# A change to a kernel

A Trainium2 kernel in raw Bass. Each change is traced through the code before it is run; then its result is given, and at the end why.

## The inputs

From the reference program:

~~~python
D_MODEL = 1024
BATCH = 1
SEQ = 512
DEPTH = 2
DEC_BATCH = 8
DEC_SEQ = 4
PAST_LEN = 256
PAGE_SIZE = 128
N_MIXERS = 2
N_ATTN_LAYERS = (DEPTH + 1) // 2
N_SSD_LAYERS = DEPTH // 2
DILATED_GROUPS = ((128, 1), (512, 4), (2048, 16))
ATTN_Q_HEADS = 16
ATTN_KV_HEADS = 4
HEAD_DIM = 128
ATTN_WIDTH = ATTN_Q_HEADS * HEAD_DIM
ATTN_KV_WIDTH = ATTN_KV_HEADS * HEAD_DIM
ATTN_SPLITS = [ATTN_WIDTH] * 3 + [ATTN_KV_WIDTH] * 3 + [ATTN_KV_WIDTH] * 3 + [ATTN_WIDTH]
ATTN_IN_DIM = sum(ATTN_SPLITS)
ROPE_THETA = 10000.0
SSD_D_INNER = 2 * D_MODEL
SSD_HEAD_DIM = 64
SSD_HEADS = SSD_D_INNER // SSD_HEAD_DIM
SSD_GROUPS = 4
SSD_HEADS_PER_GROUP = SSD_HEADS // SSD_GROUPS
SSD_STATE = 128
SSD_CONV = 4
SSD_CHUNK = 128
SSD_CONV_DIM = SSD_D_INNER + 2 * SSD_GROUPS * SSD_STATE
SSD_SPLITS = [SSD_D_INNER, SSD_CONV_DIM, SSD_HEADS]
SSD_IN_DIM = sum(SSD_SPLITS)
NORM_EPS = 1e-6
kernel_name = "hybrid_dilated_swa_mamba2_decoder_step"
_drawn_inputs = setup_inputs
def setup_inputs(seed: int = 0) -> dict:
    key = jax.random.key(seed)
    ks = jax.random.split(key, 20)
    f32 = jnp.float32
    def nrm(k, shape, scale):
        return scale * jax.random.normal(k, shape, f32)
    def kv_shape(win, batch, past):
        return (N_ATTN_LAYERS, batch, min(win, past), 2, ATTN_KV_HEADS, HEAD_DIM)
    dt0 = jnp.exp(jax.random.uniform(ks[15], (N_SSD_LAYERS, SSD_HEADS), f32,
                                     math.log(1e-3), math.log(1e-1)))
    return {
        "x_prompt": nrm(ks[0], (BATCH, SEQ, D_MODEL), 1.0),
        "x_sample": nrm(ks[1], (DEC_BATCH, DEC_SEQ, D_MODEL), 1.0),
        "cache_kv_w128": nrm(ks[2], kv_shape(DILATED_GROUPS[0][0], DEC_BATCH, PAST_LEN), 1.0),
        "cache_kv_w512": nrm(ks[3], kv_shape(DILATED_GROUPS[1][0], DEC_BATCH, PAST_LEN), 1.0),
        "cache_kv_w2048": nrm(ks[4], kv_shape(DILATED_GROUPS[2][0], DEC_BATCH, PAST_LEN), 1.0),
        "state_ssm": nrm(ks[5], (N_SSD_LAYERS, DEC_BATCH, SSD_HEADS, SSD_HEAD_DIM, SSD_STATE), 0.1),
        "state_conv": nrm(ks[6], (N_SSD_LAYERS, DEC_BATCH, SSD_CONV - 1, SSD_CONV_DIM), 1.0),
        "norm_pre": 1.0 + nrm(ks[7], (DEPTH, D_MODEL), 0.05),
        "norm_post": 1.0 + nrm(ks[8], (DEPTH, D_MODEL), 0.05),
        "attn_w_in": nrm(ks[9], (N_ATTN_LAYERS, D_MODEL, ATTN_IN_DIM), D_MODEL ** -0.5),
        "attn_w_out": nrm(ks[10], (N_ATTN_LAYERS, ATTN_WIDTH, D_MODEL), ATTN_WIDTH ** -0.5),
        "ssd_w_in": nrm(ks[11], (N_SSD_LAYERS, D_MODEL, SSD_IN_DIM), D_MODEL ** -0.5),
        "ssd_conv_w": nrm(ks[12], (N_SSD_LAYERS, SSD_CONV, SSD_CONV_DIM), SSD_CONV ** -0.5),
        "ssd_conv_b": nrm(ks[13], (N_SSD_LAYERS, SSD_CONV_DIM), 0.02),
        "ssd_dt_bias": dt0 + jnp.log(-jnp.expm1(-dt0)),
        "ssd_a_log": jnp.log(jax.random.uniform(ks[14], (N_SSD_LAYERS, SSD_HEADS), f32, 1.0, 16.0)),
        "ssd_d": 1.0 + nrm(ks[16], (N_SSD_LAYERS, SSD_HEADS), 0.1),
        "ssd_norm_w": 1.0 + nrm(ks[17], (N_SSD_LAYERS, SSD_D_INNER), 0.05),
        "ssd_w_out": nrm(ks[18], (N_SSD_LAYERS, SSD_D_INNER, D_MODEL), SSD_D_INNER ** -0.5),
    }
def setup_inputs(seed=0):
    import zlib
    import numpy as np
    out = dict(_drawn_inputs(seed))
    spreads = {}
    factors = {}
    for name, (base, spread) in spreads.items():
        noise = np.random.default_rng([zlib.crc32(name.encode()), seed]).standard_normal(out[name].shape)
        drawn = base * np.exp(spread * noise) if base else spread * noise
        out[name] = __import__('jax').numpy.asarray(drawn.astype(out[name].dtype))
    for name, factor in factors.items():
        out[name] = (out[name] * factor).astype(out[name].dtype)
    return out
~~~

## The kernel

This version passes the check below. Parts that the changes do not touch are left out, as marked.

~~~python
from contextlib import ExitStack
import numpy as np
import concourse.bass as bass
from concourse import mybir
F32 = mybir.dt.float32
F32R = mybir.dt.float32r
ALU = mybir.AluOpType
ACT = mybir.ActivationFunctionType
AX = mybir.AxisListType.X
P = 128
D = 1024
KD = D // P
SEQ = 512
NB, NT = 8, 4
# ... lines 15 to 22 left out
NH = 4
PAIR = 2
WINDOWS = ((128, 1), (512, 4), (2048, 16))
NW = len(WINDOWS)
# ... lines 27 to 33 left out
    def sb(self, name, shape, dt=F32):
        return self.ctx.enter_context(self.nc.sbuf_tensor(f"{self.tag}_{name}", shape, dt))
    def ps(self, name, shape, dt=F32):
        return self.ctx.enter_context(self.nc.psum_tensor(f"{self.tag}_{name}", shape, dt))
    def sem(self, name):
        return self.nc.alloc_semaphore(name=f"{self.tag}_{name}")
class Plan:
    def __init__(self, ahead, behind, tiles, banks, unbanked):
        self.ahead, self.behind, self.tiles, self.banks, self.unbanked = ahead, behind, tiles, banks, unbanked
# ... lines 43 to 52 left out
        self.plan, self.head, self.tail, self.base = plan, head, tail, base
# ... lines 54 to 82 left out
def norm_phase(nc, tag, xt, ident, ident_dram, uhi, ulo, pre, src, ring, w_dram, w_at):
    w, whi, wlo = ring
    with ExitStack() as ctx:
# ... lines 86 to 89 left out
        square = m.sb("square", [P, 2, D])
# ... lines 91 to 151 left out
        def _(dve):
            for step in range(TT + 2):
                if step < TT:
# ... lines 155 to 159 left out
                    dve.reciprocal(stats[0:n, i, 1:2], stats[0:n, i, 1:2]).then_inc(inv_ready, 1)
# ... lines 161 to 169 left out
                if step >= 2:
                    i, r = step - 2, ROWS[step - 2]
                    dve.wait_ge(hi_ready, i + 1)
                    dve.tensor_tensor(ulo[:, :, span[i]].rearrange("p (a k) c -> p a k c", a=2),
                                      turned[:, i % 2, :, 0:4 * r].rearrange("p a (k c) -> p a k c", k=4),
                                      uhi[:, :, span[i]].bitcast(F32).rearrange("p (a k) c -> p a k c", a=2),
                                      ALU.subtract).then_inc(lo_ready, 1)
def mix_phase(nc, tag, ring, w_out, part, y_held, y_dram, xt, x_src, ident, post, dst, uhi, ulo, pre=None, nxt=None):
    w, whi, wlo = ring
    with ExitStack() as ctx:
# ... lines 180 to 185 left out
        sums = m.sb("sums", [P, TT, KD])
        stats = m.sb("stats", [P, 6, TT])
        normed = m.sb("normed", [P, 2, D])
        square = m.sb("square", [P, D])
# ... lines 190 to 197 left out
        acc_ready, fm_ready, back_ready, rows_ready = (m.sem(n) for n in ("acc_ready", "fm_ready", "back_ready", "rows_ready"))
# ... lines 199 to 210 left out
        more = PAIR if nxt is not None else 0
# ... lines 212 to 235 left out
        def _(pe):
# ... lines 237 to 250 left out
            def turn(o):
                r = o % PAIR
                pe.wait_ge(fm_ready, o + 1)
                if o >= PAIR:
                    pe.wait_ge(rows_ready, o - 1)
                for i in range(TT):
                    last = pe.transpose(back[0:ROWS[i], r, i // (TT - 1), (i % (TT - 1)) * P:(i % (TT - 1) + 1) * P],
                                        fm[:, r, span[i]], ident[:, :])
                last.then_inc(back_ready, 1)
# ... lines 260 to 279 left out
        def _(act):
# ... lines 281 to 284 left out
            def square_rows(o):
                act.wait_ge(rows_ready, o + 1)
# ... lines 287 to 323 left out
        def _(dve):
            def add_part(o):
# ... lines 326 to 328 left out
                dve.tensor_tensor(two(fm[:, o % PAIR]), halves(acc[:, o % PAIR]), two(part[o]), ALU.add).then_inc(fm_ready, 1)
            def get_rows(o):
# ... lines 331 to 333 left out
                dve.tensor_copy(rows[0:NS, TT - 1, at], back[0:NS, r, 1, 0:P]).then_inc(rows_ready, 1)
# ... lines 335 to 338 left out
            dve.sem_inc(wlo_ready, PAIR)
            for n, k in enumerate(order):
                dve.wait_ge(yhi_ready, n + 1)
                dve.tensor_tensor(ulo[:, k, :], y[k], uhi[:, k, :].bitcast(F32), ALU.subtract).then_inc(ylo_ready, 1)
# ... lines 343 to 355 left out
            dve.tensor_copy(last_rows[0:NS, TT - 1, :], back[0:NS, 1, 1, 0:P]).then_inc(rows_ready, 1)
# ... lines 357 to 361 left out
            steps = 0
            def then(ins):
                nonlocal steps
                steps += 1
                ins.then_inc(stat_step, 1)
                dve.wait_ge(stat_step, steps)
# ... lines 368 to 370 left out
            dve.reciprocal(stats[:, 1, :], stats[:, 1, :]).then_inc(inv_ready, 1)
# ... lines 372 to 375 left out
            for step in range(TT + 3 if pre is not None else TT):
                if step < TT:
                    i, n = step, ROWS[step]
                    dve.scalar_tensor_tensor(out=xt[0:n, i, :], in0=rows[0:n, i, :], scalar=stats[0:n, 2, i:i + 1],
                                             in1=xt[0:n, i, :], op0=ALU.mult, op1=ALU.add).then_inc(h_ready, 1)
                if pre is None:
                    continue
                if 1 <= step <= TT:
# ... lines 384 to 386 left out
                    dve.reciprocal(stats[0:n, 4, i:i + 1], stats[0:n, 4, i:i + 1]).then_inc(inv_ready, 1)
# ... lines 388 to 396 left out
                if step >= 3:
                    i, r = step - 3, ROWS[step - 3]
                    dve.wait_ge(hi_ready, i + 1)
                    dve.tensor_tensor(ulo[:, :, span[i]].rearrange("p (a k) c -> p a k c", a=2),
                                      acc[:, i % 2, :, 0:4 * r].rearrange("p a (k c) -> p a k c", k=4),
                                      uhi[:, :, span[i]].bitcast(F32).rearrange("p (a k) c -> p a k c", a=2),
                                      ALU.subtract).then_inc(lo_ready, 1)
        @block.gpsimd
        def _(pool):
# ... lines 406 to 413 left out
            for o in range(KD, KD + more):
                pool.wait_ge(whi_ready, o - PAIR + 1)
                pool.tensor_tensor(wlo[:, o % PAIR], w[:, o % PAIR], whi[:, o % PAIR].bitcast(F32), ALU.subtract) \
                    .then_inc(next_low, 1)
TILES = NW * (2 + NH) + NH
CH = (P, P, P, 64)
CW = sum(CH)
# ... lines 421 to 426 stand in the diff
    w, j = divmod(t, 2 + NH)
    if j == 0:
# ... lines 429 to 431 left out
    return w * INNER + g * (NH * HD) + (j - 2) * HD
def attn_kind(t):
    if t >= NW * (2 + NH):
        return "G", t - NW * (2 + NH)
# ... lines 436 to 440 left out
SLOT = {(0, 0): 0, (0, 1): 1, (1, 0): 2, (2, 0): 3}
ATTN_AHEAD = {
# ... lines 443 to 452 left out
    10: [("S", 1, 1, 0), ("KT", 0, 0)],
    11: [("KT", 0, 1), ("S", 1, 2, 0)],
    12: [("S", 1, 3, 0)],
    13: [("KT", 0, 2)],
    14: [("KT", 0, 3)],
    15: [("V", 2), ("K", 2), ("X", 2), ("S", 2, 0, 0)],
# ... lines 459 to 471 stand in the diff
    3: [("PT", 2, 2, 0), ("PT", 3, 0, 0), ("PT", 3, 0, 1), ("PT", 3, 1, 0), ("PT", 3, 2, 0)],
}
SCORES = [item for t in range(TILES) for item in ATTN_AHEAD[t] if item[0] == "S"]
ATTN = Plan(ATTN_AHEAD, ATTN_BEHIND, TILES, 2, ("OS", "OT"))
def attention_phase(nc, uhi, ulo, ident, ring, part, yg, w_in_dram, w_out, tables, caches, y_dram, p_kv, s_kv):
    w, whi, wlo = ring
    plan = ATTN
    with ExitStack() as ctx:
# ... lines 480 to 484 left out
        q = m.sb("q", [P, NH, SEQ])
        qs = m.sb("qs", [P, NW, 4, NH, 8])
        k = m.sb("k", [P, SEQ])
# ... lines 488 to 490 left out
        k_rows = m.sb("k_rows", [P, 4, HD])
        new_rows = m.sb("new_rows", [NS, NW, 2, HD])
# ... lines 493 to 505 stand in the diff
        keys_t = m.sb("keys_t", [P, 4, CW])
        probs_s = m.sb("probs_s", [P, SW])
# ... lines 508 to 514 left out
        held_back = m.sem("held_back")
        consts_in = m.sem("consts_in")
# ... lines 517 to 527 left out
        top_ready = m.sem("top_ready")
# ... lines 529 to 539 left out
        s_inv = m.sem("s_inv")
        s_probs = m.sem("s_probs")
        s_turned = m.sem("s_turned")
# ... lines 543 to 549 stand in the diff
        scaled_ready = m.sem("scaled_ready")
        probs_t_ready = m.sem("probs_t_ready")
        head_done = m.sem("head_done")
# ... lines 553 to 562 left out
        def bank(st, item):
            return small[st.place(item)[0]]
        def filled(eng, st, item):
            b, ahead = st.place(item)
            eng.wait_ge(small_ready[b], ahead + 1)
        def free(eng, st, item):
            eng.sem_inc(small_free[st.place(item)[0]], 1)
        def strided(ap, w_, i):
            d = WINDOWS[w_][1]
            if d == 1:
                return ap[:, i * P:(i + 1) * P]
            if d == 4:
                return ap.rearrange("p (m r) -> p r m", r=4)[:, i, :]
            return ap.rearrange("p (m r) -> p r m", r=16)[:, 4 * i:4 * i + 4, :]
        def square(ap, w_):
            return ap.rearrange("p (r m) -> p r m", r=4) if WINDOWS[w_][1] == 16 else ap
        STORES = (6, 6, 12)
        @block.sync
        def _(sp):
# ... lines 582 to 587 left out
            def load_cache(g, s, kv, dst, signal):
                for c, (cache, rows) in enumerate(((0, slice(0, P)), (1, slice(0, P)), (1, slice(P, 2 * P)))):
                    src = caches[cache][0, 4 * s:4 * s + 4, rows, kv, bass.ds(g, 1), :]
                    sp.dma_start(dst[:, :, c, :], src.rearrange("n p g d -> p n (g d)")).then_inc(signal, 16)
                for t in range(NT):
                    src = caches[2][0, 4 * s:4 * s + 4, :, kv, bass.ds(g, 1), :] \
                        .rearrange("n (m r) g d -> r m n (g d)", r=16)[t]
                    sp.dma_start(dst[16 * t:16 * t + 16, :, 3, :], src).then_inc(signal, 16)
# ... lines 596 to 611 left out
            for t in range(PAIR):
                load_w(0, PAIR + t, t)
            sp.dma_start(cos[:, :], tables["cos"]).then_inc(consts_in, 16)
# ... lines 615 to 620 stand in the diff
                    if g is None and t + 2 * PAIR < KD + PAIR:
                        sp.wait_ge(wlo_ready, TILES * NG + t + PAIR + 1)
                        load_w(NG, t + 2 * PAIR, t % PAIR)
# ... lines 624 to 627 left out
                    if t == 4 and st.tail is not None and g is not None:
                        sp.wait_ge(yg_ready, (NH + 4) * (st.tail + 1))
# ... lines 630 to 668 left out
        def _(pe):
# ... lines 670 to 685 left out
            def turn(out, ins, one):
                return pe.matmul(out, ins, one, is_transpose=True, start=True, stop=True)
            def roped(g, t):
                pe.wait_ge(qk_ready, 2 * len(ROPED) * g + 2 * ROPED.index(t) + 2)
            def small_item(st, g, item):
# ... lines 691 to 717 left out
                elif what in ("SC", "SN"):
# ... lines 719 to 722 left out
                    for w_ in range(NW):
                        for ni in range(4):
                            pair = (4 * s + ni) // 2
                            if what == "SC":
                                at = (0, P, 3 * P)[w_]
                                cols = (P, 2 * P, 64)[w_]
                                rhs, o = keys_t[:, ni, at:at + cols], b[32 * ni:32 * ni + 32, at:at + cols]
                            else:
# ... lines 731 to 743 stand in the diff
                        last = turn(b[0:rows, c * P:(c + 1) * P], probs_s[:, c * P:c * P + rows], ident[:, :])
                elif what == "PN":
                    for w_ in range(NW):
                        last = turn(b[0:NS, w_ * P:(w_ + 1) * P],
# ... lines 748 to 759 stand in the diff
                    for j in range(len(UNITS[w_][u])):
                        last = turn(b[:, j * P:(j + 1) * P], probs[:, h, SLOT[w_, u], j * P:(j + 1) * P],
                                            ident[:, :])
# ... lines 763 to 777 left out
            def sample_turn(g, s):
                pe.wait_ge(s_copied, 2 * g + s + 1)
                turn(out_t[s][:, P:2 * P], rows_s[:, :], ident[:, :]).then_inc(s_out, 1)
# ... lines 781 to 817 left out
        def _(act):
# ... lines 819 to 821 left out
            def exps(g, item):
                _, w_, h, u = item
                n = SCORES.index(item)
                act.wait_ge(neg_ready, len(SCORES) * g + n + 1)
# ... lines 826 to 832 left out
            def copied(st, item, dst, src, signal, value):
                filled(act, st, item)
                act.activation(dst, src, ACT.Copy).then_inc(signal, 1)
                act.wait_ge(signal, value)
                free(act, st, item)
            act.sem_inc(whi_ready, PAIR)
            def projected(g, t):
# ... lines 840 to 843 left out
                if what[0] == "V":
# ... lines 845 to 851 left out
                    act.activation(v[:, SEQ:TOK], proj[:, t % PAIR, 1, SEQ - HALF:HALF], ACT.Copy).then_inc(v_ready, 1)
                    act.wait_ge(v_ready, NW * g + what[1] + 1)
                    act.sem_inc(proj_free[t % PAIR], 1)
                if what[0] == "G":
# ... lines 856 to 858 left out
                    act.wait_ge(gates_ready, NH * g + what[1] + 1)
                    act.sem_inc(proj_free[t % PAIR], 1)
            def out_projected(t):
# ... lines 862 to 865 left out
                act.sem_inc(proj_free[t % PAIR], 1)
# ... lines 867 to 871 left out
            def stage(st):
                if st.head is None:
                    split_high()
                for t in range(TILES):
                    if st.head is not None:
# ... lines 877 to 882 stand in the diff
                        if item[0] == "V":
                            w_ = item[1]
                            act.wait_ge(kv_stored, 16 * (sum(STORES) * g + sum(STORES[:w_])))
                            act.wait_ge(head_done, len(HEADS) * g)
                            copied(st, item, v_rows[:, w_], bank(st, item)[:, :].rearrange("p (i d) -> p i d", i=4),
# ... lines 888 to 900 left out
                        elif item[0] == "KT":
                            _, s, ni = item
                            if ni % 2 == 0:
                                if s == 1:
                                    filled(act, st, ("SC", 0))
                                copied(st, item, keys_t[:, ni, :], bank(st, item)[:, 0:CW], keys_ready,
                                       4 * g + 2 * s + ni // 2 + 1)
                        elif item[0] == "SN":
# ... lines 909 to 918 stand in the diff
                            filled(act, st, item)
                            act.wait_ge(s_rows, 2 * g + s)
                            act.activation(cached_t[:, 0:3, :], b[:, 0:3 * P].rearrange("p (c q) -> p c q", c=3), ACT.Copy)
                            act.activation(cached_t[0:64, 3, :], b[0:64, 3 * P:4 * P], ACT.Copy).then_inc(s_turned, 1)
                            act.wait_ge(s_turned, 4 * g + 2 * s + 1)
                            free(act, st, item)
                        elif item[0] == "PN":
                            copied(st, item, new_t[:, :, :],
                                   bank(st, item)[0:NS, 0:NW * P].rearrange("p (w q) -> p w q", w=NW),
# ... lines 928 to 933 left out
                        elif item[0] == "PT":
# ... lines 935 to 937 left out
                            copied(st, item, probs_t[:, n % 2, 0:cols], bank(st, item)[:, 0:cols], probs_t_ready,
                                   len(HEADS) * g + n + 1)
                    if st.head is not None:
# ... lines 941 to 954 stand in the diff
                x = proj[:, r]
                dve.wait_ge(qk_ready, 2 * len(ROPED) * g + 2 * n)
# ... lines 957 to 962 left out
                dve.sem_inc(proj_free[r], 1)
            def blocks(ap, n):
                return ap.rearrange("p (j c) -> p j c", j=n)
            def mask_and_top(st, g, item):
# ... lines 967 to 970 left out
                dst = probs[:, h, SLOT[w_, u], :]
# ... lines 972 to 984 left out
                if w_ == 0:
                    tops = [(1, 3, 0, 512)] if u == 0 else [(3, 4, 0, 256), (0, 1, 256, 384)]
                else:
                    tops = [(0, 4, 0, 512)]
                for a, z, lo, hi in tops:
                    last = dve.tensor_reduce(top[:, w_, a:z, h], blocks(dst[:, lo:hi], z - a), AX, ALU.max)
                last.then_inc(top_ready, 1)
                dve.wait_ge(top_ready, n + 1)
# ... lines 993 to 995 left out
            def sample_top(st, g, s):
                filled(dve, st, ("SC", s))
                dve.tensor_tensor(probs_s[:, 0:CW], bank(st, ("SC", s))[:, 0:CW], mask_s[:, 0:CW], ALU.add) \
                    .then_inc(s_masked, 1)
                filled(dve, st, ("SN", s))
                dve.tensor_tensor(probs_s[:, CW:SW], bank(st, ("SN", s))[:, 0:SW - CW],
                                  mask_s[:, CW + (SW - CW) * s:CW + (SW - CW) * (s + 1)], ALU.add) \
# ... lines 1003 to 1008 left out
                dve.tensor_scalar(stat_s[:, 1:2], stat_s[:, 0:1], -SCALE, None, ALU.mult).then_inc(s_neg, 1)
            def sample_normalise(g, s):
                dve.wait_ge(s_exp, 2 * g + s + 1)
                dve.reciprocal(stat_s[:, 3:4], stat_s[:, 2:3]).then_inc(s_inv, 1)
                dve.wait_ge(s_inv, 2 * g + s + 1)
                dve.tensor_scalar(probs_s[:, :], probs_s[:, :], stat_s[:, 3:4], None, ALU.mult).then_inc(s_probs, 1)
            def sample_gate(g, s):
                dve.wait_ge(s_out, 2 * g + s + 1)
                dve.wait_ge(silu_ready, g + 1)
                for j in range(2):
                    o = out_t[s][:, P:2 * P].rearrange("p (i j h k t) -> p j k h i t", i=2, j=2, h=NH, k=2)[:, j, j]
                    dst = yg[:, :, SEQ + 16 * s:SEQ + 16 * s + 16].rearrange("p h (i j t) -> p j h i t", i=2, j=2)[:, j]
# ... lines 1021 to 1050 stand in the diff
                _, h, w_, u = HEADS[n]
                dst = probs[:, h, SLOT[w_, u], :]
                if w_ == 0:
# ... lines 1054 to 1056 left out
                for a, z, lo, hi in parts:
                    x = blocks(dst[:, lo:hi], z - a)
                    f = factor[:, w_, a:z, h].unsqueeze(2).broadcast_to([P, z - a, (hi - lo) // (z - a)])
                    last = dve.tensor_tensor(x, x, f, ALU.mult)
                last.then_inc(scaled_ready, 1)
            def gate(g, h):
                dve.wait_ge(head_done, len(HEADS) * g + 4 * h + 4)
                dve.tensor_tensor(yg[:, h, 0:SEQ], yg[:, h, 0:SEQ], out_t[h % 2][:, :], ALU.mult).then_inc(yg_ready, 1)
                dve.wait_ge(yg_ready, (NH + 4) * g + 4 + h + 1)
                dve.sem_inc(out_free[h % 2], 1)
            def stage(st):
                h = st.head
                for t in range(TILES):
# ... lines 1070 to 1072 left out
                    for item, g in st.items(t):
                        if item[0] == "S":
                            mask_and_top(st, g, item)
                        elif item[0] == "KT" and item[2] % 2 == 1:
                            _, s, ni = item
                            filled(dve, st, item)
                            if s == 1:
                                filled(dve, st, ("SC", 0))
                            dve.tensor_copy(keys_t[:, ni, :], bank(st, item)[:, 0:CW]).then_inc(keys_odd_ready, 1)
                            dve.wait_ge(keys_odd_ready, 4 * g + 2 * s + ni // 2 + 1)
                            free(dve, st, item)
# ... lines 1084 to 1096 stand in the diff
                                scale(n + 5)
                            if n % 4 == 1 and n > 4:
                                gate(g, n // 4 - 1)
                            if n == len(HEADS) - 1:
                                gate(g, NH - 1)
# ... lines 1102 to 1109 stand in the diff
            def w_low(g, t):
                r = t % PAIR
                pool.wait_ge(whi_ready, TILES * g + t + 1)
                pool.tensor_tensor(wlo[:, r], w[:, r], whi[:, r].bitcast(F32), ALU.subtract).then_inc(wlo_ready, 1)
            def split_low():
                for j in range(KD):
                    pool.wait_ge(part_hi, j + 1)
                    pool.tensor_tensor(ulo[:, j, :], part[:, j, :], uhi[:, j, :].bitcast(F32), ALU.subtract).then_inc(part_lo, 1)
            pool.sem_inc(wlo_ready, PAIR)
            def stage(st):
# ... lines 1120 to 1124 left out
                for t in range(TILES if g is not None else 0):
# ... lines 1126 to 1133 left out
                    if t == 0:
                        pool.wait_ge(masked_ready, len(SCORES) * g)
# ... lines 1136 to 1141 left out
                    dst, new = (k[:, :], ks[:, w_, :]) if what[0] == "K" else (q[:, what[2], :], qs[:, w_, :, what[2], :])
                    d = WINDOWS[w_][1]
                    a, b = straight[:, 0:SEQ], crossed[:, 0:SEQ]
                    if d > 1:
                        dst = dst.rearrange("p (r m) -> p m r", r=d)
                        a, b = (x.rearrange("p (m r) -> p m r", r=d) for x in (a, b))
                    pool.tensor_tensor(dst, a, b, ALU.add).then_inc(qk_ready, 1)
# ... lines 1149 to 1151 left out
                    pool.tensor_tensor(new, a, b, ALU.add).then_inc(qk_ready, 1)
            all_groups(pool, ATTN, stage)
XBC = 6
HG = 8
# ... lines 1156 to 1158 left out
ST = 128
TAPS = 4
PRE = TAPS - 1
# ... lines 1162 to 1185 left out
    at = e * GW + t * P if kind == "Z" else INNER + channel(t, e)
# ... lines 1187 to 1217 left out
        at = 4 * i + 3
# ... lines 1219 to 1225 left out
        for at, item in SCAN:
# ... lines 1227 to 1230 left out
        for at, item in FINISH:
# ... lines 1232 to 1235 left out
    for at, item in SETUP:
# ... lines 1237 to 1247 left out
def ssd_phase(nc, uhi, ulo, ident, ring_w, held_sb, w_in_dram, w_out, tables, params, states, y_dram, p_out, s_out_dram, scratch):
# ... lines 1249 to 1256 left out
    with ExitStack() as ctx:
        m = Mem(nc, ctx, "sd")
        tri = m.sb("tri", [P, P])
        tri_s = m.sb("tri_s", [NS, NS])
        own = m.sb("own", [NS, NB])
        sel = m.sb("sel", [P, NS])
        ones = m.sb("ones", [P, P])
# ... lines 1264 to 1314 left out
        held_back = s("held_back")
        wd_in, consts_in, w_in = s("wd_in"), s("consts_in"), [s(f"w_in{r}") for r in range(PAIR)]
# ... lines 1317 to 1346 left out
        def bank(item, e):
            return small[ring(item, e) % BANKS]
        def filled(eng, item, e):
            n = ring(item, e)
            eng.wait_ge(full[n % BANKS], n // BANKS + 1)
        def hold(eng):
            eng.sem_inc(held_back, 1)
# ... lines 1354 to 1381 left out
        def _(sp):
# ... lines 1383 to 1414 left out
            for _, item, e in SSD_EVENTS:
# ... lines 1416 to 1429 left out
                elif what == "BN":
# ... lines 1431 to 1438 left out
                    if k == 0:
                        src = acs_s_dram[HG * g:HG * (g + 1)].rearrange("h i -> (h i)")
                        dst = bc[:, n % 2].rearrange("p h i -> p (h i)")[:, 0:HG * NS]
                    else:
                        src = acs_p_dram[0, HG * g:HG * (g + 1)].rearrange("h i -> (h i)")
                        dst = bc[:, n % 2].rearrange("p h i -> p (h i)")
# ... lines 1445 to 1450 left out
                elif what == "BD":
# ... lines 1452 to 1455 left out
                    for third, src in enumerate((b_hi, b_lo, b_hi)):
                        row = NB * ST
# ... lines 1458 to 1504 left out
        def _(pe):
            def turn(out, ins, one):
                return pe.matmul(out, ins, one, is_transpose=True, start=True, stop=True)
# ... lines 1508 to 1658 left out
        def _(act):
# ... lines 1660 to 1674 left out
            def first_tap(i):
# ... lines 1676 to 1678 left out
                act.activation(conv[:, n % 2, 0:COMP], raw[:, n % 2, 0:COMP], ACT.Identity,
                               scale=par[:, e % 2, t, NB * PRE:NB * PRE + 1],
# ... lines 1681 to 1846 left out
        def _(dve):
            steps = 0
            def then(ins):
                nonlocal steps
                ins.then_inc(setup, 1)
                steps += 1
                dve.wait_ge(setup, steps)
# ... lines 1854 to 1884 left out
            def tap(i, k):
# ... lines 1886 to 1892 left out
                dve.scalar_tensor_tensor(out=x, in0=raw[:, n % 2, k:k + COMP],
                                         scalar=par[:, e % 2, t, NB * PRE + k:NB * PRE + k + 1],
                                         in1=x, op0=ALU.mult, op1=ALU.add).then_inc(conv_ready, 1)
            dve.sem_inc(wlo_ready, PAIR)
# ... lines 1897 to 1902 left out
            for _, item, e in SSD_EVENTS:
# ... lines 1904 to 1911 left out
                elif what == "YH":
                    dve.wait_ge(part_hi, k + 1)
                    dve.tensor_tensor(ulo[:, k, :], part[k], uhi[:, k, :].bitcast(F32), ALU.subtract).then_inc(part_lo, 1)
# ... lines 1915 to 1920 left out
                elif what == "CB":
                    filled(dve, item, e)
                    dve.wait_ge(consts_in, 16 * SSD_CONSTS)
                    if e:
                        dve.wait_ge(weights_ready, 5 * e)
                    dve.tensor_tensor(cb[:, :, :], bank(item, e)[:, :].rearrange("p (c i) -> p c i", c=LAST),
                                      tri[:, :].unsqueeze(1).broadcast_to([P, LAST, P]), ALU.mult).then_inc(cb_ready, 1)
                elif what == "CS":
                    filled(dve, item, e)
                    dve.tensor_tensor(cb_s[:, :], bank(item, e)[0:NS, 0:NS], tri_s[:, :], ALU.mult).then_inc(cs_ready, 1)
                elif what == "CM":
# ... lines 1932 to 1934 left out
                    dve.tensor_copy(c_own[:, :].rearrange("p (n x) -> p n x", n=NB)[:, :, 0:NT],
                                    xbc[:, e % 2, C_AT, SEQ:TOK].rearrange("p (n t) -> p n t", n=NB)).then_inc(cm_ready, 1)
# ... lines 1937 to 1959 left out
                elif what == "TE":
                    n = 5 * e
                    dve.wait_ge(decay_ready, n + 1)
                    dve.wait_ge(consts_in, 16 * SSD_CONSTS)
# ... lines 1964 to 1970 left out
                    dve.tensor_reduce(to_end[0:NS, n % 2, :], own_te[:, :, :], AX, ALU.add).then_inc(te_s_ready, 1)
# ... lines 1972 to 1984 left out
                elif what == "XP":
                    dve.wait_ge(x_hi_ready, 2 * e + 2)
                    dve.tensor_tensor(x_parts[2 * NS:3 * NS, :], x_end[0:NS, (5 * e) % 2, :], x_parts[0:NS, :].bitcast(F32),
                                      ALU.subtract).then_inc(x_lo_ready, 1)
# ... lines 1989 to 2001 left out
                elif what in ("OS", "YO"):
# ... lines 2003 to 2009 left out
                    if what == "OS":
                        by = grown_s[:, :, :].rearrange("p j t -> p (j t)")
                        dve.tensor_tensor(tmp[:, 0:cols], bank(item, e)[:, 0:cols], by, ALU.mult).then_inc(off_ready, 1)
                    else:
                        by = grown[:, n % 2].rearrange("p j i -> p (j i)")
                        dve.tensor_tensor(tmp[:, :], bank(item, e)[:, :], by, ALU.mult).then_inc(off_ready, 1)
                elif what == "ST":
                    n, c = 5 * e + k, CHUNKS[k]
                    filled(dve, item, e)
                    if c == 0:
                        if e:
                            dve.wait_ge(final_ready, e)
                        dve.tensor_copy(state[:, :], bank(item, e)[:, :]).then_inc(state_ready, 1)
# ... lines 2023 to 2031 left out
                elif what == "HN":
# ... lines 2033 to 2036 left out
                    dve.tensor_tensor(x, x, bank(item, e)[:, :], ALU.add).then_inc(h0_new, 1)
# ... lines 2038 to 2042 left out
                elif what == "SUM":
# ... lines 2044 to 2047 left out
                    dve.tensor_scalar(x, bank(item, e)[:, 0:HALF], 1.0 / GW, EPS, ALU.mult, ALU.add).then_inc(var_ready, 1)
                    dve.wait_ge(var_ready, 2 * e + k + 1)
                    dve.reciprocal(x, x).then_inc(inv_ready, 1)
# ... lines 2051 to 2059 left out
        def _(pool):
# ... lines 2061 to 2081 left out
            for _, item, e in SSD_EVENTS:
# ... lines 2083 to 2122 left out
                elif what == "ZA":
                    pool.wait_ge(squares, 4 * e + 4)
                    pool.tensor_tensor(z[:, 0, :], z[:, 0, :], z[:, 1, :], ALU.add).then_inc(z_summed, 1)
                    pool.tensor_tensor(z[:, 2, :], z[:, 2, :], z[:, 3, :], ALU.add).then_inc(z_summed, 1)
                    pool.wait_ge(z_summed, 3 * e + 2)
                    pool.tensor_tensor(z[:, 0, :], z[:, 0, :], z[:, 2, :], ALU.add).then_inc(z_summed, 1)
def build(nc, x, t, out, scratch):
# ... lines 2130 to 2135 left out
    with nc.sbuf_tensor("ident", [P, P], F32) as ident, \
            nc.sbuf_tensor("uhi", [P, KD, TOK], F32R) as uhi, nc.sbuf_tensor("ulo", [P, KD, TOK], F32R) as ulo:
        with nc.sbuf_tensor("w", [P, PAIR, KD * P], F32) as w, nc.sbuf_tensor("whi", [P, PAIR, KD * P], F32R) as whi, \
                nc.sbuf_tensor("wlo", [P, PAIR, KD * P], F32R) as wlo:
            ring = (w, whi, wlo)
            with nc.cleanup_on_exit():
                with nc.sbuf_tensor("x0", [P, TT, D], F32) as xt:
                    norm_phase(nc, "n0", xt, ident, t["ident"], uhi, ulo, pre[0], source, ring, x["attn_w_in"][0],
                               [attn_columns(r, 0) for r in range(PAIR)])
            with nc.sbuf_tensor("part", [P, KD, TOK], F32) as part, nc.sbuf_tensor("yg", [P, NH, TOK], F32) as yg:
# ... lines 2146 to 2149 left out
                with nc.cleanup_on_exit():
                    first = [ssd_tile(x["ssd_w_in"][0], None, r) for r in range(PAIR)]
                    with nc.sbuf_tensor("x1", [P, TT, D], F32) as xt:
# ... lines 2153 to 2155 left out
            with nc.sbuf_tensor("xbc", [P, 2, XBC, TOK], F32) as xbc, nc.sbuf_tensor("raw", [P, 2, WIDE], F32) as raw, \
                    nc.sbuf_tensor("y", [P, 2, 4, TOK], F32) as y:
# ... lines 2158 to 2161 left out
                with nc.cleanup_on_exit():
                    with nc.sbuf_tensor("x2", [P, TT, D], F32) as xt:
# ... lines 2164 to 2166 left out
def tables():
# ... lines 2168 to 2172 left out
    def z(ok):
        return np.where(ok, 0.0, BIG).astype(np.float32)
    def ones(ok):
        return ok.astype(np.float32)
    i, j = np.arange(P)[:, None], np.arange(P)[None, :]
    masks = np.stack([z(j >= i), z(j <= i), z((j // 32 == i // 32) & (j % 32 <= i % 32))], 1)
    seq, token = i // 32, i % 4
    cached = np.concatenate([j >= token, (np.arange(2 * P)[None, :] % 4) == token,
                             (np.arange(64)[None, :] // 16) == token], 1)
# ... lines 2182 to 2187 stand in the diff
    return {
        "ident": np.eye(P, dtype=np.float32),
        "cos": np.concatenate([cos, cos]).astype(np.float32),
# ... lines 2191 to 2197 stand in the diff
_INS = ["x_prompt", "x_sample", "cache_kv_w128", "cache_kv_w512", "cache_kv_w2048", "state_ssm", "state_conv",
        "norm_pre", "norm_post", "attn_w_in", "attn_w_out", "ssd_w_in", "ssd_conv_w", "ssd_conv_b", "ssd_dt_bias",
        "ssd_a_log", "ssd_d", "ssd_norm_w", "ssd_w_out"]
_OUTS = {
    "y_prompt": (1, SEQ, D), "y_sample": (NB, NT, D),
    "p_kv_w128": (1, 1, 128, 2, NG, HD), "p_kv_w512": (1, 1, SEQ, 2, NG, HD), "p_kv_w2048": (1, 1, SEQ, 2, NG, HD),
# ... lines 2204 to 2226 left out
~~~

## The check

Each version is built for the chip and then run in the instruction-level simulator with its race detector on. The run must end, and the outputs must be finite and agree with the reference within bounds. A version can fail by a data race, a semaphore race, a deadlock, NaN or inf, wrong values, a read of memory that it has not written, or a refusal by the build. The simulator fills memory that was never written with NaN and refuses most reads of bytes that still belong to an earlier tile.

## Change 1, to the kernel above

~~~diff
--- before.py
+++ after.py
@@ -421,6 +421,8 @@
 SW = CW + NW * NS
 SCALE = float(HD) ** -0.5
 MERGE = 9
+GATHER = 4
+SQ = 32
 def attn_columns(t, g):
     if t >= NW * (2 + NH):
         return 3 * INNER + 6 * NG * HD + g * (NH * HD) + (t - NW * (2 + NH)) * HD
@@ -459,13 +461,13 @@
     16: [("S", 2, 1, 0)],
     17: [("S", 2, 2, 0)],
     18: [("S", 2, 3, 0), ("SC", 0)],
-    19: [("SN", 0), ("KT", 1, 0), ("KT", 1, 1), ("KT", 1, 2), ("KT", 1, 3), ("M", 0), ("M", 1), ("M", 2)],
-    20: [("D", 0), ("D", 1), ("D", 2), ("PC", 0), ("PN", 0), ("SC", 1), ("SN", 1)],
-    21: [("OS", 0)],
+    19: [("SN", 0), ("KT", 1, 0), ("KT", 1, 1), ("KT", 1, 2), ("KT", 1, 3), ("M",)],
+    20: [("PC", 0), ("PN", 0), ("SC", 1), ("SN", 1)],
+    21: [("OS", 0), ("F",)],
 }
 HEADS = [("PT", h, w, u) for h in range(NH) for w, u in SLOT]
 ATTN_BEHIND = {
-    0: [("OT", 0), ("PC", 1), ("PN", 1), ("F",)],
+    0: [("OT", 0), ("PC", 1), ("PN", 1)],
     1: [("OS", 1), ("PT", 0, 0, 0), ("PT", 0, 0, 1), ("PT", 0, 1, 0), ("PT", 0, 2, 0)],
     2: [("OT", 1), ("PT", 1, 0, 0), ("PT", 1, 0, 1), ("PT", 1, 1, 0), ("PT", 1, 2, 0), ("PT", 2, 0, 0), ("PT", 2, 0, 1),
         ("PT", 2, 1, 0)],
@@ -493,13 +495,14 @@
         straight = m.sb("straight", [P, TOK])
         crossed = m.sb("crossed", [P, TOK])
         probs = m.sb("probs", [P, NH, 4, 512])
-        top = m.sb("top", [P, NW, 4, NH])
+        spread = m.sb("spread", [P, 4, 4, P])
+        stat = m.sb("stat", [P, 2, NW, 4, NH])
+        top, den = stat[:, 0], stat[:, 1]
+        joined = m.sb("joined", [P, NW, 4, 2, NH])
+        most = m.sb("most", [P, 4, NH])
+        share = m.sb("share", [P, NW, 4, NH])
         neg_top = m.sb("neg_top", [P, NW, 4, NH])
-        den = m.sb("den", [P, NW, 4, NH])
         factor = m.sb("factor", [P, NW, 4, NH])
-        row_top = m.sb("row_top", [NH, NW, SEQ])
-        row_den = m.sb("row_den", [NH, NW, SEQ])
-        row_all = m.sb("row_all", [NH, SEQ])
         probs_t = m.sb("probs_t", [P, 2, 512])
         k_cache = m.sb("k_cache", [P, 4, 4, HD])
         v_cache = m.sb("v_cache", [P, 4, 4, HD])
@@ -543,7 +546,6 @@
         s_rows = m.sem("s_rows")
         s_copied = m.sem("s_copied")
         s_out = m.sem("s_out")
-        rows_ready = m.sem("rows_ready")
         merge = m.sem("merge")
         shift_exp = m.sem("shift_exp")
         factor_ready = m.sem("factor_ready")
@@ -615,6 +617,7 @@
             sp.dma_start(sin[:, :], tables["sin"]).then_inc(consts_in, 16)
             sp.dma_start(masks[:, :, :], tables["masks"]).then_inc(consts_in, 16)
             sp.dma_start(mask_s[:, :], tables["mask_s"]).then_inc(consts_in, 16)
+            sp.dma_start(spread[:, :, :, :], tables["spread"]).then_inc(consts_in, 16)
             def stage(st):
                 g = st.head
                 for t in range(TILES):
@@ -731,13 +734,15 @@
                                 rhs, o = ks[:, w_, :], b[32 * ni:32 * ni + 32, w_ * NS:(w_ + 1) * NS]
                             last = pe.matmul(o, qs[:, w_, pair].rearrange("p h t -> p (h t)"), rhs, start=True, stop=True)
                 elif what == "M":
-                    pe.wait_ge(top_ready, len(SCORES) * (g + 1))
-                    for i in range(4):
-                        last = turn(strided(b[0:NH, :], item[1], i), top[:, item[1], i, :], square(ident[:, :], item[1]))
-                elif what == "D":
                     pe.wait_ge(probs_ready, len(SCORES) * (g + 1))
                     for i in range(4):
-                        last = turn(strided(b[0:NH, :], item[1], i), den[:, item[1], i, :], square(ident[:, :], item[1]))
+                        for j in range(4):
+                            pe.matmul(b[SQ * i:SQ * (i + 1), 8 * j:8 * (j + 1)], ident[:, j::4], stat[:, :, 0, i, :],
+                                      start=True, stop=True)
+                    for a in range(4):
+                        for i in range(4):
+                            last = pe.matmul(b[:, SQ + 8 * a:SQ + 8 * (a + 1)], spread[:, a, i, :], stat[:, :, 2, i, :],
+                                             start=(i == 0), stop=(i == 3))
                 elif what == "PC":
                     pe.wait_ge(s_probs, 2 * g + item[1] + 1)
                     for c, rows in enumerate(CH):
@@ -748,12 +753,14 @@
                                             probs_s[:, CW + w_ * NS:CW + (w_ + 1) * NS], ident[:, :])
                 elif what == "F":
                     pe.wait_ge(merge, MERGE * g + MERGE)
-                    pe.sem_inc(held_back, 1)
-                    for w_ in range(NW):
+                    for i in range(4):
+                        for j in range(4):
+                            pe.matmul(b[:, NH * i:NH * (i + 1)], spread[:, i, j, :], share[:, 0, j, :],
+                                      start=(j == 0), stop=(j == 3))
+                    for a in range(4):
                         for i in range(4):
-                            at = (w_ * 4 + i) * NH
-                            row = row_den[:, 2, i * P:(i + 1) * P] if w_ == 2 else strided(row_top[:, w_, :], w_, i)
-                            last = turn(b[:, at:at + NH], row, ident[0:NH, 0:NH])
+                            last = pe.matmul(b[SQ * a:SQ * (a + 1), 4 * NH + NH * i:4 * NH + NH * (i + 1)], ident[:, i::4],
+                                             share[:, 2, a, :], start=True, stop=True)
                 elif what == "PT":
                     _, h, w_, u = item
                     pe.wait_ge(scaled_ready, len(HEADS) * g + HEADS.index(item) + 1)
@@ -877,6 +884,10 @@
                         projected(st.head, t)
                     elif t < KD:
                         out_projected(t)
+                    if t == 20 and st.head is not None:
+                        act.wait_ge(merge, MERGE * st.head + GATHER)
+                        x = joined[:, :, :, 0, :]
+                        act.activation(x, x, ACT.Exp, scale=SCALE).then_inc(shift_exp, 1)
                     if t == 0 and st.tail is not None:
                         act.activation(yg[:, :, :], yg[:, :, :], ACT.Silu).then_inc(silu_ready, 1)
                     for item, g in st.items(t):
@@ -909,10 +920,6 @@
                             act.wait_ge(s_neg, 2 * g + item[1] + 1)
                             act.activation(probs_s[:, :], probs_s[:, :], ACT.Exp, bias=stat_s[:, 1:2], scale=SCALE,
                                            accum_out=stat_s[:, 2:3]).then_inc(s_exp, 1)
-                        elif item[0] in ("M", "D"):
-                            dst = row_top if item[0] == "M" else row_den
-                            copied(st, item, dst[:, item[1], :], bank(st, item)[0:NH, :], rows_ready,
-                                   2 * NW * g + (0 if item[0] == "M" else NW) + item[1] + 1)
                         elif item[0] == "PC":
                             s = item[1]
                             b = bank(st, item)
@@ -941,14 +948,10 @@
                         for item in ATTN_AHEAD.get(t - 1, []):
                             if item[0] == "S":
                                 exps(st.head, item)
-                    if t == 20 and st.head is not None:
-                        g = st.head
-                        act.wait_ge(merge, MERGE * g + 3)
-                        act.activation(row_top[:, :, :], row_top[:, :, :], ACT.Exp, scale=SCALE).then_inc(shift_exp, 1)
             all_groups(act, ATTN, stage)
         @block.vector
         def _(dve):
-            dve.wait_ge(consts_in, 64)
+            dve.wait_ge(consts_in, 80)
             def rotate(g, t):
                 n = ROPED.index(t)
                 r = t % PAIR
@@ -1021,30 +1024,34 @@
                     dve.tensor_tensor(dst, o, dst, ALU.mult).then_inc(yg_ready, 1)
                 dve.wait_ge(yg_ready, (NH + 4) * g + 2 * s + 2)
                 dve.sem_inc(out_free[s], 1)
-            def merge_windows(g):
-                steps = MERGE * g
-                def then(ins, n):
-                    ins.then_inc(merge, 1)
-                    dve.wait_ge(merge, steps + n)
-                dve.wait_ge(rows_ready, 2 * NW * (g + 1))
-                t = row_all[:, :]
-                then(dve.tensor_tensor(t, row_top[:, 0, :], row_top[:, 1, :], ALU.max), 1)
-                then(dve.tensor_tensor(t, t, row_top[:, 2, :], ALU.max), 2)
-                wide = row_all[:, :].unsqueeze(1).broadcast_to([NH, NW, SEQ])
-                then(dve.tensor_tensor(row_top[:, :, :], row_top[:, :, :], wide, ALU.subtract), 3)
+            def merged(ins, g, n):
+                ins.then_inc(merge, 1)
+                dve.wait_ge(merge, MERGE * g + n)
+            def gather(st, g):
+                filled(dve, st, ("M",))
+                b = bank(st, ("M",))
+                merged(dve.tensor_copy(joined[:, 0::2].rearrange("p w r s h -> p w (r s h)"),
+                                       b[:, 0:2 * SQ].rearrange("p (w x) -> p w x", w=2)), g, 1)
+                free(dve, st, ("M",))
+                dve.tensor_copy(joined[:, 1].rearrange("p r s h -> p s r h"), stat[:, :, 1])
+                merged(dve.tensor_tensor(most[:, :, :], top[:, 1], joined[:, 0, :, 0, :], ALU.max), g, 2)
+                merged(dve.tensor_tensor(most[:, :, :], most[:, :, :], joined[:, 2, :, 0, :], ALU.max), g, 3)
+                x = joined[:, :, :, 0, :]
+                merged(dve.tensor_tensor(x, x, most[:, :, :].unsqueeze(1).broadcast_to([P, NW, 4, NH]), ALU.subtract), g, 4)
+            def shares(g):
                 dve.wait_ge(shift_exp, g + 1)
-                then(dve.tensor_tensor(row_den[:, :, :], row_den[:, :, :], row_top[:, :, :], ALU.mult), 4)
-                then(dve.tensor_tensor(t, row_den[:, 0, :], row_den[:, 1, :], ALU.add), 5)
-                then(dve.tensor_tensor(t, t, row_den[:, 2, :], ALU.add), 6)
-                then(dve.reciprocal(t, t), 7)
-                then(dve.tensor_tensor(row_top[:, 0:2, :], row_top[:, 0:2, :], wide[:, 0:2, :], ALU.mult), 8)
-                then(dve.tensor_tensor(row_den[:, 2, :].rearrange("p (r m) -> p m r", r=16),
-                                       row_top[:, 2, :].rearrange("p (m r) -> p m r", r=16),
-                                       t.rearrange("p (m r) -> p m r", r=16), ALU.mult), 9)
+                tops, dens = joined[:, :, :, 0, :], joined[:, :, :, 1, :]
+                x = most[:, :, :]
+                merged(dve.tensor_tensor(dens, dens, tops, ALU.mult), g, 5)
+                merged(dve.tensor_tensor(x, dens[:, 0], dens[:, 1], ALU.add), g, 6)
+                merged(dve.tensor_tensor(x, x, dens[:, 2], ALU.add), g, 7)
+                merged(dve.reciprocal(x, x), g, 8)
+                merged(dve.tensor_tensor(share[:, :, :, :], tops, x.unsqueeze(1).broadcast_to([P, NW, 4, NH]), ALU.mult), g, 9)
             def get_factors(st, g):
                 filled(dve, st, ("F",))
-                dve.tensor_copy(factor[:, :, :, :].rearrange("p w i h -> p (w i h)"),
-                                bank(st, ("F",))[:, 0:NW * 4 * NH]).then_inc(factor_ready, 1)
+                dve.tensor_copy(factor[:, 1], share[:, 1])
+                dve.tensor_copy(factor[:, 0::2].rearrange("p w i h -> p w (i h)"),
+                                bank(st, ("F",))[:, 0:2 * 4 * NH].rearrange("p (w x) -> p w x", w=2)).then_inc(factor_ready, 1)
                 dve.wait_ge(factor_ready, g + 1)
                 free(dve, st, ("F",))
             def scale(n):
@@ -1084,13 +1091,14 @@
                         elif item[0] == "SN":
                             dve.wait_ge(s_turned, 4 * g + 2 * item[1])
                             sample_top(st, g, item[1])
+                        elif item[0] == "M":
+                            gather(st, g)
                         elif item[0] == "F":
-                            sample_gate(g, 0)
                             get_factors(st, g)
                             for n in range(6):
                                 scale(n)
-                        elif item[0] == "OT" and item[1] == 1:
-                            sample_gate(g, 1)
+                        elif item[0] == "OT":
+                            sample_gate(g, item[1])
                         elif item[0] == "PT":
                             n = HEADS.index(item)
                             if n + 5 >= 6 and n + 5 < len(HEADS):
@@ -1102,8 +1110,8 @@
                     if t == 19 and h is not None:
                         sample_normalise(h, 0)
                     if t == 20 and h is not None:
+                        shares(h)
                         sample_normalise(h, 1)
-                        merge_windows(h)
             all_groups(dve, ATTN, stage)
         @block.gpsimd
         def _(pool):
@@ -2182,6 +2190,7 @@
     new, new_token = np.arange(NS)[None, :] // NT, np.arange(NS)[None, :] % NT
     fresh = [(new == 4 * s + seq) & ((new_token <= token) if w == 0 else (new_token == token))
              for s in range(2) for w in range(NW)]
+    spread = np.stack([np.stack([(i // 32 == a) & (j == 4 * (i % 32) + q) for q in range(4)], 1) for a in range(4)], 1)
     tri = i <= j
     si, sj = np.arange(NS)[:, None], np.arange(NS)[None, :]
     tri_s = (si <= sj) & (si // NT == sj // NT)
@@ -2191,7 +2200,7 @@
         "sin": np.concatenate([sin, -sin]).astype(np.float32),
         "masks": masks,
         "mask_s": z(np.concatenate([cached] + fresh, 1)),
-        "tri": ones(tri), "tri_s": ones(tri_s), "ones": np.ones((P, P), np.float32),
+        "spread": ones(spread), "tri": ones(tri), "tri_s": ones(tri_s), "ones": np.ones((P, P), np.float32),
         "own": ones(si // NT == np.arange(NB)[None, :]),
         "sel": np.tile(np.eye(NS, dtype=np.float32), (P // NS, 1)),
     }
~~~

### Trace

1. The hunks, in order.
- Constants: `GATHER = 4` and `SQ = 32` are added.
- Schedule: `("M", w)` and `("D", w)` become one `("M",)` at t=19. `("F",)` moves from the tail's t=0 to the head's t=21.
- SBUF: `row_top`, `row_den`, `row_all` and separate `top`/`den` go. `spread`, `stat` (with views `top`, `den`), `joined`, `most` and `share` come.
- Semaphores: `rows_ready` of this phase goes.
- SP: a fifth constant DMA loads `spread`.
- PE: M becomes 16 single plus 16 accumulating matmuls, and F likewise. `pe.sem_inc(held_back, 1)` goes.
- ACT: the exp moves to the start of t=20, over `joined`. The M/D copies go.
- DVE: the constants wait becomes 80. `gather` and `shares` replace `merge_windows`, and `get_factors` changes. `sample_gate(g, 0)` moves to OT 0.
- Tables: `spread` is added.

2. Space. The removed rows take 6144+6144+2048 = 14336 bytes per partition. `spread` takes 4·4·128·4 = 8192, and `joined`, `most` and `share` take 384+64+192. `stat` equals the old `top` plus `den`. The total shrinks.

3. Constants. The DMAs are cos, sin, masks, mask_s and spread, so 5·16 = 80, and the wait is `dve.wait_ge(consts_in, 80)`. It needs the full sum, so no subset meets it. PE reads `spread` first in M, after `pe.wait_ge(probs_ready, ...)`. Those counts follow ACT's `neg_ready` wait, which follows DVE's work after the 80. The load is ordered through that chain.

4. Does the table have the right shape and content? The inner stack gives [128, q, 128] and the outer gives [128, a, q, 128]. Entry (p, a, q, j) is 1 when p//32 == a and j == 4(p%32)+q. `i` and `j` are still the aranges there, because `tri = i <= j` follows. The DMA shape matches `[P, 4, 4, P]`.

5. M, window 0. Tile i, row p is position 128i+p. The target is residue r, row m, position 4m+r. `ident[:, j::4]` picks rows 4q+j, and the output is partition 32i+q, columns 8j. Position 128i+4q+j equals 4(32i+q)+j. For i=3, j=2, q=5 both give 406. The output starts at 0/32/64/96 with 32 columns, which is a legal column tile.

6. M, window 2. Tile i, row 32a+M is position 16M+4i+a, so the target is m=4M+i, residue a. `spread[:, a, i, :]` sends row 32a+M to column 4M+i, and the result goes to columns 32+8a. The four i values fill disjoint rows, and the others add zero. Could a later `start` spoil an earlier group? The Trainium skill, on PSUM, says the first matmul clears bits and not data over bank × quadrants. Each group of four finishes before the next starts, so nothing half-summed is cleared.

7. Could 0·NaN enter those sums? `top` gets tiles (1,3), (3,4), (0,1) for window 0 and (0,4) elsewhere, so all tiles are written for every head. `den` was read in full by the old D under the same `probs_ready` value. All rows are filled before M.

8. Operand form. The moving operand `stat[:, :, 0, i, :]` is [128,2,4] with strides 48 and 1, while the output is [.,8]. Does the builder want equal free shapes? Element counts agree at 8 and the order (s h) matches `joined`'s last two axes. The Trainium skill describes operands as step/count lists and does not say that both sides need the same split. This stays a small build risk.

9. Bank traffic at t=19. PE does SN 0, four KT, then M. M waits for the last exps, S(2,3,0), which ACT issues after its t=19 items. ACT first needs `projected(19)`. KT(1,2) shares a bank with KT(1,0), and ACT frees that only after `projected(19)`, so PE's projection must already precede these items in the passing code. ACT's items there need SN and KT, which lie before M, and DVE's `sample_top` for `s_neg`, which lies before `gather`. No cycle forms among the printed waits.

10. `gather`. After `filled`, `joined[:, 0::2]` takes [128,2,32] from columns 0:64, all four quadrants written. The bank is freed after `merge` reaches 9g+1. The unsignalled copy to `joined[:, 1]` moves `stat[:, :, 1]` ([P,2,4,4]) into `p s r h`, which matches. Its first reader is step 4. Two later DVE instructions have been waited on by then, and the Trainium skill calls the Vector queue strict FIFO and says one intervening operation removes the stale read. That closes it.

11. Exp and shares. ACT waits 9g+4 and increments `shift_exp`, and DVE waits g+1. On t=20, DVE reaches `shares` after SN 1, which needs PC 0, PN 0 and ACT copies. ACT's exp stands before them and needs only t=19 work. `s_exp` for SN 1 does not depend on `shares`. Steps 5 to 9 bring `merge` to 9g+9. Formula: tops become exp(SCALE(top−max)), dens are multiplied, summed and inverted, and share = tops/total, as before.

12. F. Window 0, tile i, row c needs m=32i+c//4, r=c%4. `spread[:, i, j, :]` with `share[:, 0, j, :]` gives exactly that at c=4(p%32)+j. Window 2, row 32a+M, tile i needs m=4M+i, r=a, and `ident[:, i::4]` with `share[:, 2, a, :]` gives it. Columns 0:16 and 16:32 match `factor[:, 0::2]`; window 1 needs no move and is copied directly.

13. Reuse. `share` is rewritten by DVE at the next t=20, after `filled(F)` proved PE's reads. `den` is rewritten by ACT after its `merge` wait, which follows M and DVE's copy of `den`. `top` is rewritten by DVE after `filled(M)`. `factor` is rewritten at t=21 after the previous group's scales, which DVE's `head_done` wait in `gate` covers through PE's `scaled_ready` waits, and its `scale` readers follow the `factor_ready` wait.

14. `sample_gate(g, 0)` at OT 0 waits `s_out` 2g+1 and `silu_ready` g+1. PE's turn and ACT's Silu need nothing that DVE does later. The `yg_ready` order s0, s1, heads is kept.

15. The removed `held_back` increment. Any wait on `held_back` in this phase is in left-out lines, and its declaration remains. In the other phase `hold(eng)` lets any engine raise it, which looks like a spacer and not a counted signal. The old F had dependent data as the stationary operand. The new one loads `spread` or `ident`, so an early weight load is harmless. Not closed by a printed line.

16. The ring. Group totals change by −5: six M/D become one, while F only moves. `place` and `all_groups` are left out. If they demanded an even count per group, parity would matter. The printed lines do not show this, and both sides take bank and count from the same `st.place(item)`.

17. Weighing. The printed index maps, counts and waits agree. The riskiest new access is DVE's read of M's bank with `stat`, closed by `filled(dve, st, ("M",))` behind PE's `probs_ready` wait. Remaining doubts are the hidden ring arithmetic, the hidden users of `held_back` and the 3-D moving operand. A pass is forecast.

Verdict before the run: it passes the check (chance of passing: 71 in 100).

### Result

The version passed the check. It also gave the right result on a Trainium2 chip.

## Why change 1 passed

A near version failed with a data race:

~~~text
PsumBankConflict: PSUM bank conflict (core 0): PE WRITE(at_small1) and the earlier PE WRITE(at_small1) both use PSUM bank 5, partitions 0-31, and nothing orders them: the earlier instruction is PE instruction #1199 and engine PE is only synchronized with PE instructions through #1163. PSUM collision: two Tensor Engine matmuls from different row tiles (stationary operands at SBUF partitions 0 and 32, tiling mode 32x128) write the same PSUM bank quadrant (partitions 0-127 and 0-127) without ordering. The PE array runs different row tiles of one tiling mode concurrently; on trn2 this is NRT error 1004 (PSUM_COLLISION) at 4 or more fp32 columns per matmul and silently wrong sums at 1-2 columns.
[cut]
~~~

From that version to this one (the hunks that bear on the fault; 2 others are left out):

~~~diff
--- before.py
+++ after.py
@@ -741,7 +741,6 @@
                                       start=True, stop=True)
                     for a in range(4):
-                        at = slice(SQ * a, SQ * (a + 1))
                         for i in range(4):
-                            last = pe.matmul(b[:, SQ + 8 * a:SQ + 8 * (a + 1)], spread[at, i, :], stat[at, :, 2, i, :],
+                            last = pe.matmul(b[:, SQ + 8 * a:SQ + 8 * (a + 1)], spread[:, a, i, :], stat[:, :, 2, i, :],
                                              start=(i == 0), stop=(i == 3))
                 elif what == "PC":
@@ -756,7 +755,6 @@
                     pe.wait_ge(merge, MERGE * g + MERGE)
                     for i in range(4):
-                        at = slice(SQ * i, SQ * (i + 1))
                         for j in range(4):
-                            pe.matmul(b[:, NH * i:NH * (i + 1)], spread[at, j, :], share[at, 0, j, :],
+                            pe.matmul(b[:, NH * i:NH * (i + 1)], spread[:, i, j, :], share[:, 0, j, :],
                                       start=(j == 0), stop=(j == 3))
                     for a in range(4):
@@ -2193,5 +2191,5 @@
     fresh = [(new == 4 * s + seq) & ((new_token <= token) if w == 0 else (new_token == token))
              for s in range(2) for w in range(NW)]
-    spread = np.stack([j == 4 * (i % 32) + q for q in range(4)], 1)
+    spread = np.stack([np.stack([(i // 32 == a) & (j == 4 * (i % 32) + q) for q in range(4)], 1) for a in range(4)], 1)
     tri = i <= j
     si, sj = np.arange(NS)[:, None], np.arange(NS)[None, :]
~~~

The easiest break is in the new accumulating matmuls of `M` and `F`, which send all their results into one PSUM bank. The Trainium skill's PSUM and TensorE pages decide it. Matmuls of different row tiles run concurrently, different row tiles may not write one bank at once, and the row tile comes from the operands' start partition in SBUF.

The near version sliced the contraction with `spread[at, i, :], stat[at, :, 2, i, :]` and `spread[at, j, :], share[at, 0, j, :]`. Its stationary operands therefore started at partitions 0, 32, 64 and 96. The message reports two such writes, from partitions 0 and 32 in mode 32x128, unordered in bank 5. It does not say whether the pair belongs to `M` or `F`; both had the form, with 8 and 4 fp32 columns per matmul.

The passing version reads `spread[:, a, i, :], stat[:, :, 2, i, :]` and `spread[:, i, j, :], share[:, 0, j, :]`, so each matmul contracts over all 128 partitions and only one row tile exists. The table term `(i // 32 == a)` does the former slicing with zeros. The zeros are harmless because every entry of `top`, `den` and `share` is finite by then. The 32-row outputs at `SQ * i` and `SQ * a` are column tiles on disjoint partitions, which the skill allows in one bank.

The trace in hindsight. The forecast was right. The index maps of steps 5, 6 and 12 recount correctly (406 on both sides), as do the byte counts of step 2.

The trace missed the row-tile question. Step 5 checked only the column tile and step 6 only the written bits; neither asked where the stationary operands start. Step 7's finite inputs do support the zero-masked form.

The pass settles step 8 (a [2,4] moving operand into 8 columns builds) and, for this run, step 16's ring count. Steps 9, 15 and 16 rested partly on left-out lines, and step 15's reading of `held_back` is a guess that agrees with the chip run without being proved by it.

To carry over. When a change adds several matmuls into one PSUM bank, note the SBUF start partition and row count of each stationary operand. If they fall in different row tiles of one tiling mode and write the same bank quadrant, queue order does not keep the writes apart; contracting over all 128 partitions with a zero-masked operand does, provided the masked-out data is finite.
